# A change to a kernel

A Trainium2 kernel in raw Bass. Each change is traced through the code before it is run; then its result is given, and at the end why.

## The inputs

From the reference program:

~~~python
D_MODEL = 1024
BATCH = 1
SEQ = 512
DEPTH = 2
HEAD_DIM = 64
D_FF = 4 * D_MODEL
RMS_EPS = 1e-6
RWKV_HEADS = 8
RWKV_WIDTH = RWKV_HEADS * HEAD_DIM
RWKV_DECAY_LORA = 64
RWKV_A_LORA = 64
RWKV_GATE_LORA = 128
RWKV_GN_EPS = 6.4e-4
RWKV_SIZES = (RWKV_WIDTH, RWKV_WIDTH, RWKV_WIDTH, RWKV_DECAY_LORA, RWKV_A_LORA, RWKV_GATE_LORA)
RWKV_COLS = sum(RWKV_SIZES)
GDN_HEADS = 8
GDN_WIDTH = GDN_HEADS * HEAD_DIM
GDN_CONV = 4
GDN_CHUNK = 64
GDN_SIZES = (3 * GDN_WIDTH, GDN_HEADS, GDN_HEADS, GDN_WIDTH)
GDN_COLS = sum(GDN_SIZES)
EVEN_COLS = RWKV_COLS + GDN_COLS
EVEN_MIX_WIDTH = RWKV_WIDTH + GDN_WIDTH
DSA_HEADS = 8
DSA_KV_HEADS = 2
DSA_GROUP = DSA_HEADS // DSA_KV_HEADS
DSA_WIDTH = DSA_HEADS * HEAD_DIM
IDX_HEADS = 8
IDX_DIM = 64
DSA_TOPK_MAX = 256
DSA_Q_BLOCK = 128
MOBA_HEADS = 8
MOBA_WIDTH = MOBA_HEADS * HEAD_DIM
MOBA_BLOCK = 256
MOBA_TOPK = 3
MOBA_Q_BLOCK = 32
ODD_COLS = sum(ODD_SIZES)
ODD_MIX_WIDTH = DSA_WIDTH + MOBA_WIDTH
~~~

The reference program's inputs, by name, type and shape:

~~~text
x: float32 [1, 512, 1024]
norm1_g: float32 [2, 1024]
norm2_g: float32 [2, 1024]
mlp_w1: float32 [2, 1024, 4096]
mlp_w2: float32 [2, 4096, 1024]
ev_w_in: float32 [1, 1024, 3856]
ev_w_out: float32 [1, 1024, 1024]
rwkv_mu: float32 [1, 1792]
rwkv_w0: float32 [1, 512]
rwkv_w2: float32 [1, 64, 512]
rwkv_a0: float32 [1, 512]
rwkv_a2: float32 [1, 64, 512]
rwkv_g2: float32 [1, 128, 512]
rwkv_k_k: float32 [1, 512]
rwkv_k_a: float32 [1, 512]
rwkv_r_k: float32 [1, 8, 64]
rwkv_lnx_w: float32 [1, 512]
rwkv_lnx_b: float32 [1, 512]
gdn_conv_w: float32 [1, 4, 1536]
gdn_a_log: float32 [1, 8]
gdn_dt_bias: float32 [1, 8]
gdn_norm_w: float32 [1, 64]
od_w_in: float32 [1, 1024, 2888]
od_w_out: float32 [1, 1024, 1024]
dsa_q_norm: float32 [1, 64]
dsa_k_norm: float32 [1, 64]
idx_k_ln_w: float32 [1, 64]
idx_k_ln_b: float32 [1, 64]
moba_q_norm: float32 [1, 64]
moba_k_norm: float32 [1, 64]
~~~

## The kernel

This version passes the check below. Parts that the changes do not touch are left out, as marked.

~~~python
from contextlib import ExitStack, contextmanager
import numpy as np
import concourse.bass as bass
from concourse import mybir
F32 = mybir.dt.float32
F32R = mybir.dt.float32r
I32 = mybir.dt.int32
ALU = mybir.AluOpType
ACT = mybir.ActivationFunctionType
AX = mybir.AxisListType
P = 128
SEQ = 512
D = 1024
DFF = 4096
HD = 64
KT = D // P
TT = SEQ // P
W = SEQ
NH = 8
PAIRS = NH // 2
# ... lines 21 to 24 left out
UW = 256
USLOT = UW + NH
LEVELS = 6
RMS_EPS = 1e-6
# ... lines 29 to 64 left out
def trunk_kernel(nc, a, out):
    ctx = ExitStack()
    with ctx:
        def sem(name):
            return ctx.enter_context(nc.semaphore(name))
        ARENA, PARTS = 53000, 28224
        X_HI, PW_HI, X_LO = 6696, 12968, 46760
        with nc.sbuf_tensor("below_x_hi", [P, X_HI], F32), nc.sbuf_tensor("x_hi", [P, KT, W], F32R) as PH, \
                nc.sbuf_tensor("below_pw", [P, PW_HI - X_HI - KT * W], F32), \
                nc.sbuf_tensor("pw_hi", [P, 3, KT, P], F32R) as PWH, nc.sbuf_tensor("pw_lo", [P, 3, KT, P], F32R) as PWL:
            pass
        lower = ctx.enter_context(nc.sbuf_tensor("lower", [P, PARTS], F32))
        with nc.sbuf_tensor("below_x_lo", [P, X_LO - PARTS], F32), nc.sbuf_tensor("x_lo", [P, KT, W], F32R) as PL:
# ... lines 78 to 82 left out
        AH, AL, HL, HH = (parts(n_, 1, KT, W)[:, 0] for n_ in ("a_hi", "a_lo", "h_lo", "h_hi"))
        WHB, WLB = (ctx.enter_context(nc.sbuf_tensor(n_, [P, 2, KT * USLOT], F32R)) for n_ in ("w_hi", "w_lo"))
        ps = ctx.enter_context(nc.psum_tensor("ps", [P, 8, 512], F32))
        bank = [ps[:, i, :] for i in range(8)]
# ... lines 87 to 99 left out
        def wide(x):
            return x.rearrange("p n w -> p (n w)")
        XT = grid(carve(KT * W), KT, W)
        o_const = carve(4 * P)
        CONST = flat(o_const, 4 * P)
        IDENT, ONES, HEADS2, INCL = (flat(o_const + i * P, P) for i in range(4))
# ... lines 106 to 123 left out
        BETA, GLOG, GTMP, GCUM = by_chunk(NH), by_chunk(NH), by_chunk(NH), by_chunk(NH)
# ... lines 125 to 128 left out
        NMEAN, VAR, RSTD, UNUSED = small(NH), small(16), small(16), small(4)
# ... lines 130 to 143 left out
        RKV, GQKV = grid(o_rkv, 12, W), grid(o_gqkv, 12, W)
# ... lines 145 to 149 left out
        XIN = grid(o_gqkv, TT, D)
        PR, PR2 = flat(o_z, P), flat(o_z + P, P)
        SQ = [None] + [grid(o_ring + 4 * W, KT, W)] * 3
# ... lines 153 to 158 left out
        RS = [flat(carve(W), W)] + [flat(o_ring + 12 * W, W)] * 3
        JUNK, DIAG, ABF = flat(o_g, D), flat(o_bon, W), flat(o_gqkv + 8 * W, W)
        SQ_KK, SQ_GQ = [SQ_KKS[:, c * W:(c + 1) * W] for c in range(4)], [Z[:, c, :] for c in range(4)]
        SQ_GK = [WA, GD, G2, LW2]
        HALVES = (slice(0, HD), slice(HD, P))
# ... lines 164 to 192 left out
        RAW = flat(o_ht, 2 * KT * USLOT).rearrange("p (s k n) -> p s k n", s=2, k=KT)
# ... lines 194 to 200 left out
        o_bias = PARTS
        BIASW = P * TT * (TT + 1) // 2
        BIAS = grid(o_bias, 2, BIASW)
        o_att = o_bias + 2 * BIASW
        SQ1, SQK = [grid(o_att, 4, W), grid(o_att + 4 * W, 4, W)], grid(o_att + 9 * W, 2, W)
        RT = grid(o_att, 4, W)
        o_wh1, o_wl1 = PARTS + 4 * KT * W + KT * USLOT, PARTS + 4 * KT * W + 3 * KT * USLOT
        PT = [[grid(o_att, TT, W), grid(o_att + TT * W, TT, W)], [grid(o_wh1, TT, W), grid(o_wl1, TT, W)]]
        assert o_att + (2 * TT + 3) * W <= PARTS + 2 * KT * W
        ZB = [grid(o, 2, W) for o in (o_att + 2 * TT * W, o_ring + 16 * W, o_ring + 18 * W, o_score,
                                      o_score + 2 * W)]
        assert o_score + 4 * W <= PARTS
        NZ = len(ZB)
        PV = [L1[:, 20, :], flat(o_att + (2 * TT + 2) * W, W)]
        RB = DIST
        RSW = [flat(o_score + 4 * W + i * P, P) for i in range(3)]
        assert o_score + 4 * W + 3 * P <= PARTS
        OUTT = grid(work, TT, D)
        at = dict(norm1=0, norm2=16, mu=32, w0=46, a0=50, k_k=54, k_a=58, r_k=62, lnx_w=66,
# ... lines 220 to 222 left out
        def pc(name, i):
            return PC[:, at[name] + i:at[name] + i + 1]
# ... lines 225 to 228 left out
        bank_filled, bank_read = sem("bank_filled"), sem("bank_read")
# ... lines 230 to 244 left out
              for c in range(4)]
        tiles += [("GV0", 0, GDN_QKV + 1024, P)] + [("GV1", c, GDN_QKV + 1152 + c * P, P) for c in range(3)]
        tiles += [("Z", c, GDN_Z + c * P, P) for c in range(4)]
# ... lines 248 to 254 stand in the diff
        q_fin = 287
        VIW = P + NH
        u_out, u_mlp = [0, 48], [4, 52]
        u_ikv, u_iq, u_kv, u_dq, u_mq, u_mk, u_mv = 36, 37, 39, 40, 42, 44, [46, 47]
        (dma_gain, dma_par, dma_late, dma_out, ident, consts, squares, rms, h_ready, topk_rounds,
         pads_zero, lora_shifted, lora_act, conv_out, conv_used, kk_ready, sq_grp, rs_grp, bonus_in, gate_in, gate_ln,
         glog_ready, gcum_ready, l0_dve, l0_act, mix_ready, h1_ready, h_hi, h_lo, mix_hi, mix_lo, hi_ready,
         lo_ready, h1_sq, h1_hi, sq_sum, p_filled, pw_hi, pw_lo, p_hi, p_lo, token_sq, diag_ready) = (sem(n) for n in (
             "dma_gain dma_par dma_late dma_out ident consts squares rms h_ready topk_rounds "
             "pads_zero lora_shifted lora_act conv_out conv_used kk_ready sq_grp rs_grp bonus_in gate_in gate_ln "
             "glog_ready gcum_ready l0_dve l0_act mix_ready h1_ready h_hi h_lo mix_hi mix_lo hi_ready "
             "lo_ready h1_sq h1_hi sq_sum p_filled pw_hi pw_lo p_hi p_lo token_sq diag_ready").split())
        dma_x, p_read = [sem("dma_x0"), sem("dma_x1")], [sem("p_read_dve"), sem("p_read_act")]
        pr_full = [sem("pr_full0"), sem("pr_full1")]
        raw_full = [sem("raw_full0"), sem("raw_full1")]
# ... lines 270 to 278 left out
             "r_kk r_lt r_rbm r_kd r_mkv r_x1 r_ks r_u r_y r_rs e_state e_og e_oc "
             "e_sqg e_sqr e_var e_ln e_rstd e_on r_tr r_tg").split())
# ... lines 281 to 290 stand in the diff
        LAG = 2
        VALUES, SUMS = 7, 6
        def slope(b, p):
            return float(np.float32(2.0) ** np.float32(-0.5 * (2 * (b % PAIRS * 2 + p) + b // PAIRS + 1)))
# ... lines 295 to 301 stand in the diff
        ev, od = a["ev_w_in"][0], a["od_w_in"][0]
        def raw_count(u):
            return 16 * (u // 2 + 1) + (48 if u >= (u_ikv, u_kv)[u % 2] else 0)
        def unit_cols(u):
            return USLOT if u == u_ikv else UW
        def as_f32(x):
# ... lines 308 to 318 stand in the diff
        @block.sync
        def _(sp):
            def rows(dst, vec):
                sp.dma_start(dst, vec).then_inc(dma_par, 16)
# ... lines 323 to 398 left out
            for i in (1, 3):
                sp.wait_ge(fin_dve, i // 2 + 1)
                sp.dma_start(out[0, i * P:(i + 1) * P, 512:D], OUTT[:, i, 512:D]).then_inc(dma_out, 16)
            sp.wait_ge(dma_out, 16 * 2 * TT)
        @block.tensor
        def _(pe):
            def take(q, dyn=0):
                if q >= 8:
                    pe.wait_ge(bank_read, dyn + (q - 7))
                return bank[q % 8]
# ... lines 409 to 422 stand in the diff
                    if waits is not None:
                        waits[0](k)
                    pe.matmul(o, wh, xh, start=(i_ == 0), stop=False)
                    pe.matmul(o, wl, xh, start=False, stop=False)
                for i_, (k, wh, wl, xh, xl) in enumerate(pairs):
                    if waits is not None:
                        waits[1](k)
                    mm = pe.matmul(o, wh, xl, start=False, stop=(i_ == n_ - 1))
                return mm
# ... lines 432 to 441 left out
            def first_tiles():
# ... lines 443 to 449 left out
                for u in range(2):
                    for k in range(KT):
                        pe.wait_ge(p_read[0], p_reads(pq["x"] + k))
                        mm = pe.matmul(o[u], PWH[:, u, k, :], PL[:, k, :], start=False, stop=(k == KT - 1))
# ... lines 454 to 460 left out
            for k in range(KT):
# ... lines 462 to 464 left out
                for i in range(TT):
                    mm = pe.transpose(o[:, i * P:(i + 1) * P], XIN[:, i, k * P:(k + 1) * P], IDENT)
# ... lines 467 to 470 left out
            for i in range(TT):
                mm = pe.matmul(o[:, i * P:(i + 1) * P], ONES, DIAG[:, i * P:(i + 1) * P], start=True, stop=True)
# ... lines 473 to 481 left out
            for i in range(TT):
                mm = pe.transpose(o[:, 16 * i:16 * i + 16], ABF[0:16, i * P:(i + 1) * P], IDENT[0:16, 0:16])
# ... lines 484 to 502 left out
            for part in HALVES:
                for i, rows in enumerate(HALVES):
                    mm = pe.matmul(o[part, 64 + 32 * i:96 + 32 * i], HEADS2[:, rows], wide(GLOG),
# ... lines 506 to 527 left out
            def turn(b, src, done):
                for j in range(PAIRS):
                    mm = pe.transpose(bank[b][:, j * P:(j + 1) * P], src[:, j, :], IDENT)
# ... lines 531 to 533 left out
            def head_products(s, b, lhs, span, done):
                two = span.rearrange("p (a n) -> p a n", a=2)
                for j in range(PAIRS):
                    for k, first in ((0, 0), (1, 0), (0, 1), (1, 1)):
# ... lines 538 to 540 left out
                        mm = pe.matmul(ps[HALVES[k], b + p, j * P:(j + 1) * P].rearrange("p (a t) -> p a t", a=2),
# ... lines 542 to 632 left out
            def state_sums(s, k, reads_above=True):
# ... lines 634 to 636 left out
                def outer(b, lhs, rhs, start):
                    for j in range(PAIRS):
                        for p in range(2):
                            mm = pe.matmul(ps[HALVES[p], b, j * HD:(j + 1) * HD], lhs[part, j, p, :],
# ... lines 641 to 648 left out
            def half_added(k, b, mats, vals):
                part = HALVES[k]
                for h_ in range(NH):
                    j, q = h_ // 2, h_ % 2
                    mm = pe.matmul(ps[part, b, h_ * HD:(h_ + 1) * HD], mats[part, j, q, :], vals[part, j, q, :],
# ... lines 654 to 731 left out
            keep_busy(bank[3], 1)
# ... lines 733 to 735 left out
            pe.wait_ge(bank_read, Q0)
            pe.sem_inc(bank_filled, Q0)
            def split_unit(u, q, xh, xl, dyn_u=0, dyn_q=0, waits=None, ks=tuple(range(KT))):
                pe.wait_ge(lo_ready, dyn_u + (u + 1))
                for b in range(2):
                    cols = slice(b * P, (b + 1) * P)
# ... lines 742 to 750 stand in the diff
                    pe.wait_ge(bank_read, 48 + q_m2[1] + max(k, 3) + 1)
                    if half == 1 and b == 0:
                        pe.wait_ge(fin_act, TT)
                    for i in range(TT):
                        mm = pe.transpose(bank[(q_m2[1] + i) % 8][:, b * P:(b + 1) * P],
# ... lines 756 to 761 stand in the diff
                        split_unit(u_mlp[l] + v, q_m1[l] + 2 * v, AH, AL, i * 8, i * 16)
                    hidden = (lambda k: pe.wait_ge(h1_hi, i * 8 + (32 * l + k + 1)),
                              lambda k: pe.wait_ge(h1_ready, i * 8 + (32 * l + 4 + k + 1)))
                    for v in range(4):
                        split_unit(u_mlp[l] + 4 + v, q_m2[l] + 2 * v, HH, HL, i * 8, i * 16,
                                   hidden if v == 0 else None)
                n, u = 2 * l + 1, u_mlp[l]
# ... lines 769 to 775 stand in the diff
                        pe.matmul(o[:, :], w_low(u)[:, k, cols], AH[:, k, :], start=False, stop=False)
                pe.wait_ge(sq_sum, sums_to(n + 1))
                pe.matmul(sums[:, :], ONES, SQ[n][:, 0, :], start=True, stop=True).then_inc(bank_filled, 1)
# ... lines 779 to 801 stand in the diff
                for b in range(2):
                    cols = slice(b * P, (b + 1) * P)
                    products(take(q_m2[l] + 6 + b, 48)[:, :],
                             [(k, w_high(u)[:, k, cols], w_low(u)[:, k, cols], HH[:, k, :], HL[:, k, :])
                              for k in range(KT)]).then_inc(bank_filled, 1)
                    turned_tiles(1, range(2) if b == 0 else range(2, 4))
            def projected(l, xh, xl, waits, ks):
                for v in range(4):
                    split_unit(u_out[l] + v, q_out[l] + 2 * v, xh, xl, waits=waits if v == 0 else None, ks=ks)
# ... lines 811 to 832 stand in the diff
                products(take(q)[:, :], [(k, w_high(u)[:, k, cols], w_low(u)[:, k, cols], HH[:, k, :], HL[:, k, :])
                                         for k in range(KT)]).then_inc(bank_filled, 1)
            def mv(v):
                u = u_mv[v]
                pe.wait_ge(lo_ready, u + 1)
                for i in range(TT):
                    token_major(take(q_mv[v * TT + i])[:, 0:UW], i, w_high(u)[:, :, 0:UW],
                                w_low(u)[:, :, 0:UW])\
                        .then_inc(bank_filled, 1)
            def index_products(i):
                for hh in range(NH):
                    p, j = hh % 2, hh // 2
                    pe.matmul(take(q_idx[(i - 1) * NH + hh])[:, 0:P * (i + 1)],
                              L1[p * HD:(p + 1) * HD, 16 + j, i * P:(i + 1) * P],
                              L1[p * HD:(p + 1) * HD, 20, 0:P * (i + 1)],
# ... lines 848 to 854 stand in the diff
            pe.wait_ge(n_used, 1)
            pe.wait_ge(bank_read, q_iq[3] + 1)
# ... lines 857 to 860 left out
            def head_sums(n, q, x):
                pe.wait_ge(n_sq, n)
                for t in range(x.shape[1]):
                    pe.matmul(take(q + t)[:, :], HEADS2, x[:, t, :], start=True, stop=True)\
                        .then_inc(bank_filled, 1)
            for v in range(2):
                split_unit(u_dq + v, q_dq[2 * v], HH, HL)
# ... lines 868 to 888 left out
            def turned(n):
                i, rows, wdt = rows_of(n)
                for p in range(2):
# ... lines 892 to 894 left out
                    for s in range(i + 1):
                        mm = pe.transpose(bank[4 + p][:, s * P:(s + 1) * P],
                                          ZB[n % NZ][:, p, s * P:(s + 1) * P], IDENT)
                    mm.then_inc(at_t, 1)
            def values(b):
# ... lines 900 to 903 left out
                for s in range(TT):
                    for p in range(2):
                        mm = pe.matmul(bank[VALUES][p * HD:(p + 1) * HD, s * P:W],
# ... lines 907 to 910 left out
            def row_sums(n):
# ... lines 912 to 915 left out
                mm = pe.transpose(bank[SUMS][:, rows], RSW[n % 3], IDENT)
# ... lines 917 to 935 left out
        def _(act):
            t = Tally(act, act_step)
            def filled(q, dyn=0):
                act.wait_ge(bank_filled, dyn + (q + 1))
            def src(q):
                return bank[q % 8]
            for i, name in enumerate(("norm1_g", "norm2_g")):
                act.dma_start(PR[16 * i:16 * i + 16, :], a[name].rearrange("l (c p) -> (l c) p", p=P))\
                   .then_inc(dma_gain, 16)
            act.dma_start(XIN[:, :, 512:D], x_rows[:, :, 512:D]).then_inc(dma_x[1], 16)
            def norm(n, ready, between=lambda k: None):
# ... lines 947 to 955 stand in the diff
                act.activation(RS[n], src(q_norm[n])[:, :], ACT.Ln, bias=RMS_EPS, scale=1.0 / D)\
                   .then_inc(bank_read, 1)
                act.wait_ge(bank_read, q_norm[n] + 1)
                act.activation(RS[n], RS[n], ACT.Exp, scale=-0.5).then_inc(rms, 1)
            def weight_hi(u, dyn=0, q_done=None, dyn_q=0):
                act.wait_ge(raw_full[u % 2], dyn + raw_count(u))
                if q_done is not None:
# ... lines 963 to 972 stand in the diff
                if u >= 3:
                    act.wait_ge(p_filled, tile_q[u - 3] + 1)
                act.activation(PWH[:, u % 3, :, 0:w], PRAW[:, u % 2, :, 0:w], ACT.Copy).then_inc(pw_hi, 1)
            def inverse_norm(name, squared):
                q = pq[name]
                for c in range(4):
                    act.wait_ge(p_filled, q + c + 1)
                    act.activation(squared[c], bank[(q + c) % 8], ACT.Ln, bias=1e-6).then_inc(p_read[1], 1)
                act.wait_ge(p_read[1], p_reads(q + 3))
                for c in range(4):
                    last = act.activation(squared[c], squared[c], ACT.Exp, scale=-0.5)
# ... lines 984 to 1126 left out
            def turned_out(s):
                rows = slice(s * P, (s + 1) * P)
                act.wait_ge(f_tr, s + 1)
                for j in range(4):
                    last = act.activation(R[:, j, rows], bank[6][:, j * P:(j + 1) * P], ACT.Identity,
                                          bias=pc("lnx_b", j), scale=pc("lnx_w", j))
# ... lines 1133 to 1194 left out
            def norm_and_weights(l, n):
                def between(k):
                    if k % 2 == 1:
                        weight_hi(u_out[l] + k // 2 + 2, q_done=q_out[l] + k)
                norm(n, q_out[l], between)
            def mlp(l):
                def quarter(i, units):
                    for v in range(8):
                        if v < 4:
                            for b in (2 * v, 2 * v + 1):
                                sq = SQT[:, b % 4, :]
                                act.wait_ge(bank_read, i * 16 + (q_m1[l] + b + 1))
                                act.activation(sq, sq, ACT.Square).then_inc(h1_sq, 1)
                                act.wait_ge(h1_sq, i * 8 + (32 * l + b + 1))
                                act.activation(HH[:, b, :], sq, ACT.Copy).then_inc(h1_hi, 1)
                        if v < units:
# ... lines 1211 to 1242 stand in the diff
            for b in range(2):
                evacuate(q_iq[b], 16 + b)
            weight_hi(u_iq + 2, q_done=q_iq[1])
            def mv(v):
                for i in range(TT):
                    q = q_mv[v * TT + i]
                    filled(q)
                    act.activation(VALL[:, i, 512 + v * UW:512 + (v + 1) * UW],
                                   src(q)[:, 0:UW], ACT.Copy).then_inc(bank_read, 1)
            def inverse_rms(q, x):
                for c in range(x.shape[1]):
                    filled(q + c)
                    act.activation(x[:, c, :], src(q + c)[:, :], ACT.Ln, bias=RMS_EPS,
                                   scale=1.0 / HD).then_inc(bank_read, 1)
# ... lines 1257 to 1352 left out
        def _(dve):
            t = Tally(dve, dve_step)
            mul, add, sub = ALU.mult, ALU.add, ALU.subtract
            def filled(q, dyn=0):
                dve.wait_ge(bank_filled, dyn + (q + 1))
            def src(q):
                return bank[q % 8]
# ... lines 1360 to 1371 left out
                dve.scalar_tensor_tensor(out=PL[:, k, :], in0=o, scalar=pc("norm1", k), in1=as_f32(PH[:, k, :]),
                                         op0=mul, op1=sub).then_inc(p_read[0], 1)
# ... lines 1374 to 1391 left out
            def convolved(name, c, i):
                q, o = normed(name, c)
                dst = GQKV[:, i, :]
# ... lines 1395 to 1424 left out
            for i, col in enumerate((DQN, MQN)):
                half = slice(i * PAIRS, (i + 1) * PAIRS)
# ... lines 1427 to 1478 left out
            dve.scalar_tensor_tensor(out=wide(GQ), in0=wide(GQ), scalar=float(HD) ** -0.5,
                                     in1=wide(Z), op0=mul, op1=mul)
# ... lines 1481 to 1488 left out
            def gated_inputs():
                for c in range(4):
                    q = pq["Z"] + c
# ... lines 1492 to 1507 stand in the diff
                y = x[part, s, :].rearrange("p (j q) -> p j q", q=2)
                return y.unsqueeze(3).broadcast_to([part.stop - part.start, PAIRS, 2, n])
# ... lines 1510 to 1708 left out
            last_mixed()
            for i, k in enumerate(MIXED):
                dve.wait_ge(mix_hi, i + 1)
# ... lines 1712 to 1718 stand in the diff
            def residual(l):
                n = 2 * l + 1
# ... lines 1721 to 1733 stand in the diff
                    dve.wait_ge(h1_ready, i * 8 + (32 * l + b + 1))
                    dve.scalar_tensor_tensor(out=SQT[:, b % 4, :], in0=src(q)[:, :], scalar=0.0, in1=RS[2 * l + 1],
                                             op0=ALU.max, op1=mul).then_inc(bank_read, 1)
                def hidden_lo(i, b):
                    dve.wait_ge(h1_hi, i * 8 + (32 * l + b + 1))
                    dve.tensor_tensor(HL[:, b, :], SQT[:, b % 4, :], as_f32(HH[:, b, :]), sub).then_inc(h1_ready, 1)
# ... lines 1740 to 1745 left out
                def add_out(i, k):
                    filled(q_m2[l] + k, i * 16)
                    dve.tensor_tensor(XT[:, k, :], XT[:, k, :], src(q_m2[l] + k)[:, :], add)\
                       .then_inc(bank_read, 1)
                with dve.Fori(0, 3) as i:
                    last(i)
# ... lines 1752 to 1764 stand in the diff
            dve.scalar_tensor_tensor(out=IK, in0=src(q_ikm)[:, :], scalar=-1.0 / HD, in1=IK,
                                     op0=mul, op1=add).then_inc(ik_centred, 1)
            dve.wait_ge(ik_centred, 1)
            dve.sem_inc(bank_read, 1)
            dve.wait_ge(n_rs, 1)
            t.link(dve.scalar_tensor_tensor(out=IK, in0=IK, scalar=pc2(LNW), in1=SQ1[0][:, 0, :],
                                            op0=mul, op1=mul))
            dve.tensor_scalar(IK, IK, pc2(LNB), None, add).then_inc(n_used, 1)
            u = 0
            for i in range(1, TT):
                for hh in range(NH):
                    wdt = P * (i + 1)
                    dve.wait_ge(bank_read, q_idx[u] + 1)
# ... lines 1778 to 1846 left out
            def inverse(n):
                cols = slice(n % 8 * 2, n % 8 * 2 + 2)
# ... lines 1849 to 1876 left out
        def _(pool):
# ... lines 1878 to 1949 left out
            for s in range(TT):
# ... lines 1951 to 1959 left out
                else:
                    rows = slice(s * P, (s + 1) * P)
                    for j in range(PAIRS):
                        pool.tensor_scalar(BON[:, j, rows], BON[:, j, rows], pc("lnx_b", j), None, ALU.add)\
# ... lines 1964 to 1967 left out
            def weight_lo(u, dyn=0):
                pool.wait_ge(hi_ready, dyn + (u + 1))
                w = unit_cols(u)
                pool.tensor_tensor(w_low(u)[:, :, 0:w], RAW[:, u % 2, :, 0:w],
                                   as_f32(w_high(u)[:, :, 0:w]), ALU.subtract)\
                    .then_inc(lo_ready, 1)
            def weights(first, last):
                with pool.Fori(0, (last - first) // 2) as i:
# ... lines 1976 to 1989 stand in the diff
                d = SCORE[:, i - 1, P * i:P * (i + 1)]
                pool.affine_select(out=d, in_=d, pattern=[[-1, P]], compare_op=ALU.is_ge,
                                   fill=CAUSAL_FILL, base=0, channel_multiplier=1).then_inc(idx_masked, 1)
            weight_lo(u_dq + 1)
            weights(u_mq, u_out[1])
            weight_lo(u_out[1])
# ... lines 1996 to 2034 left out
~~~

## The check

Each version is built for the chip and then run in the instruction-level simulator with its race detector on. The run must end, and the outputs must be finite and agree with the reference within bounds. A version can fail by a data race, a semaphore race, a deadlock, NaN or inf, wrong values, a read of memory that it has not written, or a refusal by the build. The simulator fills memory that was never written with NaN and refuses most reads of bytes that still belong to an earlier tile.

## Change 1, to the kernel above

~~~diff
--- before.py
+++ after.py
@@ -248,7 +248,7 @@
         tile_q = [pq[n_] + c for n_, c, _, _ in tiles]
         q_out, q_m1, q_m2 = [71, 214], [80, 223], [88, 231]
         q_norm = [None, 79, 144, 222]
-        q_ik, q_v, q_ikm, q_iq, q_ikv = 145, 146, 148, [149, 150, 152, 153], 151
+        q_v, q_ik, q_ikm, q_iq, q_ikv = [145, 147], 146, 148, [149, 150, 152, 153], 151
         q_idx, q_k = [154 + u + u // NH for u in range(3 * NH)], [162, 171]
         q_dq, q_k2n, q_mq, q_dqn = [180, 181, 182, 183], 184, [186, 187, 192, 193], 188
         q_mk, q_mqn, q_mv, q_mkn = [194, 195, 200, 201], 196, [202, 203, 204, 205, 210, 211, 212, 213], 206
@@ -281,10 +281,10 @@
         (inv_m, inv_q0, inv_x, inv_xm, inv_y, inv_t, inv_q, inv_done) = (sem(n) for n in (
             "inv_m inv_q0 inv_x inv_xm inv_y inv_t inv_q inv_done").split())
         LAST = LEVELS - 1
-        (n_sq, n_rs, n_used, ik_centred, dist_ready, idx_acc, idx_masked,
+        (n_sq, n_rs, n_used, ik_centred, dist_ready, idx_acc, idx_masked, half_filled, cols_added, half_ln,
          fin_turned, fin_act, fin_dve, r_rss, r_qs, bon_ready, at_qk, at_z, at_p, at_ri, at_t, at_rw, at_rs, at_rb, at_o, at_pv) = (
              sem(n) for n in (
-                 "n_sq n_rs n_used ik_centred dist_ready idx_acc idx_masked "
+                 "n_sq n_rs n_used ik_centred dist_ready idx_acc idx_masked half_filled cols_added half_ln "
                  "fin_turned fin_act fin_dve r_rss r_qs bon_ready at_qk at_z at_p at_ri at_t at_rw at_rs at_rb at_o at_pv").split())
         at_pt = [sem("at_pt_act"), sem("at_pt_dve")]
         STEPS = 2 * PAIRS * TT
@@ -295,7 +295,11 @@
         MIXED = (4, 5, 6, 7, 0, 1, 2, 3)
         LAST_OR, SPARE = 2, (2, 0)
         def sums_to(n):
-            return (0, 0, KT - 1, 2 * KT - 4, 3 * KT - 5)[n]
+            return (0, 0, KT - 1, 2 * KT - 2, 3 * KT - 3)[n]
+        def split_to(n):
+            return (0, 0, KT, 3 * KT)[n]
+        def squares_to(n):
+            return (0, 0, KT, 2 * KT + 4)[n]
         def rows_of(n):
             return n % TT, slice((n % TT) * P, (n % TT + 1) * P), P * (n % TT + 1)
         block = ctx.enter_context(nc.Block())
@@ -308,11 +312,16 @@
             return x.bitcast(F32)
         def packed(slots, u):
             w = unit_cols(u)
-            return slots[:, u % 2, 0:KT * w].rearrange("p (k n) -> p k n", k=KT)
+            slot = u % 2 if u < u_ikv else 1 - u % 2
+            return slots[:, slot, 0:KT * w].rearrange("p (k n) -> p k n", k=KT)
         def w_high(u):
             return packed(WHB, u)
         def w_low(u):
             return packed(WLB, u)
+        def packed_in(parts_):
+            return wide(parts_)[:, 0:KT * UW].rearrange("p (k n) -> p k n", k=KT)
+        def columns_of(half):
+            return slice(half * (W // 2), (half + 1) * (W // 2))
         x_rows = a["x"][0].rearrange("(t p) d -> p t d", p=P)
         def kmaj(w):
             return w.rearrange("(k p) n -> p k n", p=P)
@@ -409,14 +418,17 @@
             def keep_busy(o, n):
                 for _ in range(n):
                     pe.matmul(o, ONES, CONST, start=True, stop=True)
-            def norm(n):
-                o = take(q_norm[n])
-                pe.wait_ge(sq_sum, sums_to(n + 1))
-                pe.matmul(o[:, :], ONES, SQ[n][:, 0, :], start=True, stop=False)
+            def half_sums(half):
+                cols = columns_of(half)
+                o = take(q_norm[2]) if half == 0 else bank[q_norm[2] % 8]
+                if half == 1:
+                    pe.wait_ge(half_ln, 1)
+                pe.wait_ge(sq_sum, sums_to(3) - (2 if half == 0 else 0))
+                pe.matmul(o[:, cols], ONES, SQ[2][:, 0, cols], start=True, stop=False)
                 for k in range(KT - 2, KT):
-                    pe.wait_ge(squares, KT * (n - 1) + k + 1)
-                    mm = pe.matmul(o[:, :], ONES, SQ[n][:, k, :], start=False, stop=(k == KT - 1))
-                mm.then_inc(bank_filled, 1)
+                    pe.wait_ge(squares, squares_to(2) + 4 * half + k + 1)
+                    mm = pe.matmul(o[:, cols], ONES, SQ[2][:, k, cols], start=False, stop=(k == KT - 1))
+                mm.then_inc(half_filled if half == 0 else bank_filled, 1)
             def products(o, pairs, waits=None):
                 n_ = len(pairs)
                 for i_, (k, wh, wl, xh, xl) in enumerate(pairs):
@@ -742,9 +754,20 @@
                     products(take(q + b, dyn_q)[:, :],
                              [(k, w_high(u)[:, k, cols], w_low(u)[:, k, cols], xh[:, k, :], xl[:, k, :])
                               for k in ks], waits if b == 0 else None).then_inc(bank_filled, 1)
-            def normed_split(n):
-                return (lambda k: pe.wait_ge(h_hi, KT * (n - 1) + k + 1),
-                        lambda k: pe.wait_ge(h_lo, KT * (n - 1) + k + 1))
+            def half_tile(o, half, wh, wl, xh, xl, waits=None, between=None):
+                x_cols = columns_of(half)
+                for k in range(KT):
+                    if waits is not None:
+                        pe.wait_ge(h_hi, waits + k + 1)
+                    pe.matmul(o[:, x_cols], wh[:, k, :], xh[:, k, x_cols], start=(k == 0), stop=False)
+                    pe.matmul(o[:, x_cols], wl[:, k, :], xh[:, k, x_cols], start=False, stop=False)
+                if between is not None:
+                    between()
+                for k in range(KT):
+                    if waits is not None:
+                        pe.wait_ge(h_lo, waits + k + 1)
+                    mm = pe.matmul(o[:, x_cols], wh[:, k, :], xl[:, k, x_cols], start=False, stop=(k == KT - 1))
+                return mm
             def turned_tiles(half, tiles_):
                 for b in tiles_:
                     k = 4 * half + b
@@ -756,6 +779,21 @@
                                           XT[:, k, i * P:(i + 1) * P], IDENT)
                         if b == 3:
                             mm.then_inc(fin_turned, 1)
+            def by_halves():
+                u0 = u_mlp[0] + 6
+                for half in range(2):
+                    for v, (wh, wl) in enumerate(((w_high(u0), w_low(u0)), (packed_in(AH), packed_in(AL)))):
+                        if half == 0:
+                            pe.wait_ge(lo_ready, 24 + (u0 + v + 1))
+                        for b in range(2):
+                            q = q_m2[0] + 4 + 2 * v + b
+                            o = take(q, 48) if half == 0 else bank[q % 8]
+                            if half == 1:
+                                pe.wait_ge(cols_added, 2 * v + b + 1)
+                            cols = slice(b * P, (b + 1) * P)
+                            sums = (lambda: half_sums(0)) if half == 1 and v == 0 and b == 0 else None
+                            half_tile(o, half, wh[:, :, cols], wl[:, :, cols], HH, HL, between=sums)\
+                                .then_inc(half_filled if half == 0 else bank_filled, 1)
             def mlp(l):
                 def quarter(i, first):
                     for v in range(first, 4):
@@ -769,7 +807,7 @@
                 pe.wait_ge(lo_ready, u + 1)
                 sums, tile0, tile1 = take(q_norm[n]), take(q_m1[l]), take(q_m1[l] + 1)
                 for k in range(KT):
-                    pe.wait_ge(h_hi, KT * (n - 1) + k + 1)
+                    pe.wait_ge(h_hi, split_to(n) + k + 1)
                     for b, o in enumerate((tile0, tile1)):
                         cols = slice(b * P, (b + 1) * P)
                         pe.matmul(o[:, :], w_high(u)[:, k, cols], AH[:, k, :], start=(k == 0), stop=False)
@@ -779,23 +817,22 @@
                 for b, o in enumerate((tile0, tile1)):
                     cols = slice(b * P, (b + 1) * P)
                     for k in range(KT):
-                        pe.wait_ge(h_lo, KT * (n - 1) + k + 1)
+                        pe.wait_ge(h_lo, split_to(n) + k + 1)
                         mm = pe.matmul(o[:, :], w_high(u)[:, k, cols], AL[:, k, :], start=False,
                                        stop=(k == KT - 1))
                     mm.then_inc(bank_filled, 1)
                 quarter(0, 1)
-                if l == 0:
-                    with pe.Fori(1, 4) as i:
-                        quarter(i, 0)
-                    return
                 with pe.Fori(1, 3) as i:
                     quarter(i, 0)
                 for v in range(4):
                     split_unit(u_mlp[l] + v, q_m1[l] + 2 * v, AH, AL, 24, 48)
                 hidden = (lambda k: pe.wait_ge(h1_hi, 24 + (32 * l + k + 1)),
                           lambda k: pe.wait_ge(h1_ready, 24 + (32 * l + 4 + k + 1)))
-                for v in range(3):
+                for v in range(2 if l == 0 else 3):
                     split_unit(u_mlp[l] + 4 + v, q_m2[l] + 2 * v, HH, HL, 24, 48, hidden if v == 0 else None)
+                if l == 0:
+                    by_halves()
+                    return
                 turned_tiles(0, range(4))
                 u = u_mlp[l] + 7
                 pe.wait_ge(lo_ready, 24 + (u + 1))
@@ -811,22 +848,36 @@
                 mlp(l)
             projected(0, HH, HL, (lambda k: pe.wait_ge(mix_hi, MIXED.index(k) + 1),
                                   lambda k: pe.wait_ge(mix_lo, MIXED.index(k) + 1)), MIXED)
-            norm(2)
-            keep_busy(take(q_norm[2] + 1)[:, :], 5)
-            u = u_ikv
-            pe.wait_ge(lo_ready, u + 1)
-            products(take(q_ik)[:, :], [(k, w_high(u)[:, k, 0:P], w_low(u)[:, k, 0:P], HH[:, k, :],
-                                         HL[:, k, :]) for k in range(KT)], normed_split(2)).then_inc(bank_filled, 1)
             def token_major(o, i, wh, wl):
                 rows = slice(i * P, (i + 1) * P)
                 return products(o, [(k, HH[:, k, rows], HL[:, k, rows], wh[:, k, :], wl[:, k, :])
                                     for k in range(KT)])
-            for v in range(2):
-                o = take(q_v + v)
+            def index_key(half):
+                o = take(q_ik) if half == 0 else bank[q_ik % 8]
+                mm = half_tile(o, half, w_high(u_ikv)[:, :, 0:P], w_low(u_ikv)[:, :, 0:P], HH, HL,
+                               waits=split_to(2) + half * KT, between=(lambda: half_sums(1)) if half == 0 else None)
+                if half == 1:
+                    mm.then_inc(bank_filled, 1)
+            def value_tiles(v):
+                o = take(q_v[v])
                 for i in range(2):
-                    mm = token_major(o[:, i * VIW:(i + 1) * VIW], 2 * v + i, w_high(u)[:, :, P:USLOT],
-                                     w_low(u)[:, :, P:USLOT])
+                    mm = token_major(o[:, i * VIW:(i + 1) * VIW], 2 * v + i, w_high(u_ikv)[:, :, P:USLOT],
+                                     w_low(u_ikv)[:, :, P:USLOT])
                 mm.then_inc(bank_filled, 1)
+            def index_queries(half):
+                for b in range(2):
+                    cols = slice(b * P, (b + 1) * P)
+                    o = take(q_iq[b]) if half == 0 else bank[q_iq[b] % 8]
+                    mm = half_tile(o, half, w_high(u_iq)[:, :, cols], w_low(u_iq)[:, :, cols], HH, HL)
+                    if half == 1:
+                        mm.then_inc(bank_filled, 1)
+            pe.wait_ge(lo_ready, u_ikv + 1)
+            index_key(0)
+            value_tiles(0)
+            pe.wait_ge(lo_ready, u_iq + 1)
+            index_queries(0)
+            index_key(1)
+            value_tiles(1)
             def unit_tile(u, b, q):
                 cols = slice(b * P, (b + 1) * P)
                 pe.wait_ge(lo_ready, u + 1)
@@ -848,7 +899,7 @@
                               start=True, stop=True).then_inc(bank_filled, 1)
             pe.wait_ge(bank_read, q_ik + 1)
             pe.matmul(take(q_ikm)[:, :], HEADS2, L1[:, 20, :], start=True, stop=True).then_inc(bank_filled, 1)
-            split_unit(u_iq, q_iq[0], HH, HL)
+            index_queries(1)
             pe.wait_ge(n_sq, 1)
             pe.matmul(take(q_ikv)[:, :], HEADS2, SQ1[0][:, 0, :], start=True, stop=True).then_inc(bank_filled, 1)
             split_unit(u_iq + 1, q_iq[2], HH, HL)
@@ -947,9 +998,8 @@
                 for k in range(KT):
                     act.wait_ge(bank_read, ready + k + 1)
                     act.activation(SQ[n][:, k, :], XT[:, k, :], ACT.Square).then_inc(squares, 1)
-                    if n % 2 == 1:
-                        act.activation(AH[:, k, :], XT[:, k, :], ACT.Copy,
-                                       scale=pc("norm2", n // 2 * KT + k)).then_inc(h_hi, 1)
+                    act.activation(AH[:, k, :], XT[:, k, :], ACT.Copy,
+                                   scale=pc("norm2", n // 2 * KT + k)).then_inc(h_hi, 1)
                     between(k)
                 filled(q_norm[n])
                 act.wait_ge(bank_read, q_norm[n])
@@ -963,10 +1013,36 @@
                     filled(q_done, dyn_q)
                 w = unit_cols(u)
                 act.activation(w_high(u)[:, :, 0:w], RAW[:, u % 2, :, 0:w], ACT.Copy).then_inc(hi_ready, 1)
-            def h_split(n):
+            def spare_hi():
+                u = u_mlp[0] + 7
+                act.wait_ge(raw_full[u % 2], 3 * 64 + raw_count(u))
+                filled(q_m1[0] + 7, 48)
+                act.activation(packed_in(AH), RAW[:, u % 2, :, 0:UW], ACT.Copy).then_inc(hi_ready, 1)
+            def h_split(half):
+                cols = columns_of(half)
                 for k in range(KT):
-                    act.wait_ge(h_ready, k + 1)
-                    act.activation(HH[:, k, :], SQ[n][:, k, :], ACT.Copy).then_inc(h_hi, 1)
+                    act.wait_ge(h_ready, half * KT + k + 1)
+                    act.activation(HH[:, k, cols], SQ[2][:, k, cols], ACT.Copy).then_inc(h_hi, 1)
+            def half_square(half, k):
+                cols = columns_of(half)
+                if half == 0:
+                    act.wait_ge(cols_added, k - 3)
+                else:
+                    act.wait_ge(bank_read, q_norm[2] - 8 + k + 1)
+                act.activation(SQ[2][:, k, cols], XT[:, k, cols], ACT.Square).then_inc(squares, 1)
+            def half_rms(half):
+                cols, o = columns_of(half), src(q_norm[2])
+                if half == 0:
+                    act.wait_ge(half_filled, 5)
+                    act.activation(RS[2][:, cols], o[:, cols], ACT.Ln, bias=RMS_EPS, scale=1.0 / D).then_inc(half_ln, 1)
+                else:
+                    filled(q_norm[2])
+                    act.wait_ge(bank_read, q_norm[2])
+                    act.activation(RS[2][:, cols], o[:, cols], ACT.Ln, bias=RMS_EPS, scale=1.0 / D).then_inc(half_ln, 1)
+                act.wait_ge(half_ln, half + 1)
+                if half == 1:
+                    act.sem_inc(bank_read, 1)
+                act.activation(RS[2][:, cols], RS[2][:, cols], ACT.Exp, scale=-0.5).then_inc(rms, 1)
             def tile_hi(u):
                 w = tiles[u][3]
                 act.wait_ge(pr_full[u % 2], 16 * (u // 2 + 1))
@@ -1211,32 +1287,49 @@
                             weight_hi(u_mlp[l] + 2 + v, i * 64, q_m1[l] + 2 * v + 1, i * 16)
                 with act.Fori(0, 3) as i:
                     quarter(i, 8)
-                quarter(3, 6)
+                quarter(3, 5 if l == 0 else 6)
             for k in MIXED:
                 act.wait_ge(mix_ready, 2 * TT - 1 if k >= 4 else 2 * TT)
                 act.activation(HH[:, k, :], (R if k < 4 else GQ)[:, k % 4, :], ACT.Copy).then_inc(mix_hi, 1)
             weight_hi(1)
             norm_and_weights(0, 1)
             mlp(0)
-            norm(2, q_norm[2] - 8,
-                 lambda k: weight_hi(u_ikv, q_done=q_norm[2] - 3) if k == 5 else
-                 act.activation(UNUSED, ONES[:, 0:4], ACT.Ln) if k == 6 else None)
-            h_split(2)
-            weight_hi(u_ikv + 1, q_done=q_norm[2] - 1)
+            spare_hi()
+            for k in range(4):
+                act.wait_ge(bank_read, q_norm[2] - 8 + k + 1)
+                act.activation(SQ[2][:, k, :], XT[:, k, :], ACT.Square).then_inc(squares, 1)
+            weight_hi(u_ikv, q_done=q_norm[2] - 5)
+            half_square(0, 4)
+            half_square(0, 5)
+            act.activation(UNUSED, ONES[:, 0:4], ACT.Ln)
+            half_square(0, 6)
+            half_square(0, 7)
+            half_rms(0)
+            half_square(1, 4)
+            h_split(0)
+            half_square(1, 5)
+            weight_hi(u_iq, q_done=q_norm[2] - 3)
+            half_square(1, 6)
+            act.activation(UNUSED, ONES[:, 0:4], ACT.Ln)
+            half_square(1, 7)
+            half_rms(1)
             def evacuate(q, tile):
                 filled(q)
                 act.activation(L1[:, tile, :], src(q)[:, :], ACT.Copy).then_inc(bank_read, 1)
-            evacuate(q_ik, 20)
-            for v in range(2):
-                filled(q_v + v)
+            def value_rows(v):
+                filled(q_v[v])
                 for i in range(2):
-                    vin = src(q_v + v)[:, i * VIW:i * VIW + P].rearrange("p (g d) -> p g d", g=2)
+                    vin = src(q_v[v])[:, i * VIW:i * VIW + P].rearrange("p (g d) -> p g d", g=2)
                     act.activation(VALL[:, 2 * v + i, 0:512].rearrange("p (g r d) -> p g r d", g=2, r=4),
                                    vin.unsqueeze(2).broadcast_to([P, 2, 4, HD]), ACT.Copy)
                 act.activation(IW[:, 2 * v:2 * v + 2, :],
-                               src(q_v + v)[:, 0:2 * VIW].rearrange("p (i c) -> p i c", i=2)[:, :, P:VIW],
+                               src(q_v[v])[:, 0:2 * VIW].rearrange("p (i c) -> p i c", i=2)[:, :, P:VIW],
                                ACT.Copy, scale=float(NH) ** -0.5).then_inc(bank_read, 1)
-            weight_hi(u_iq + 1, q_done=q_v + 1)
+            value_rows(0)
+            h_split(1)
+            evacuate(q_ik, 20)
+            value_rows(1)
+            weight_hi(u_iq + 1, q_done=q_v[1])
             act.wait_ge(ik_centred, 1)
             act.activation(SQ1[0][:, 0, :], L1[:, 20, :], ACT.Square).then_inc(n_sq, 1)
             act.wait_ge(bank_read, q_ikm + 1)
@@ -1492,16 +1585,17 @@
                     read0(dve.tensor_tensor(Z[:, c, :], filled0(q), RS[0], mul), q)
                 dve.wait_ge(p_read[1], sum(readers))
                 dve.sem_inc(bank_read, Q0)
-            def norm(n):
-                dst = SQ[n]
-                dve.wait_ge(rms, n + 1)
+            def normed_half(half):
+                cols = columns_of(half)
+                dve.wait_ge(rms, half + 3)
                 for k in range(KT):
-                    g = pc("norm1", (n // 2) * KT + k)
-                    dve.scalar_tensor_tensor(out=dst[:, k, :], in0=XT[:, k, :], scalar=g, in1=RS[n],
-                                             op0=mul, op1=mul).then_inc(h_ready, 1)
-                for k in range(KT):
-                    dve.wait_ge(h_hi, KT * (n - 1) + k + 1)
-                    dve.tensor_tensor(HL[:, k, :], dst[:, k, :], as_f32(HH[:, k, :]), sub).then_inc(h_lo, 1)
+                    dve.scalar_tensor_tensor(out=SQ[2][:, k, cols], in0=XT[:, k, cols], scalar=pc("norm1", KT + k),
+                                             in1=RS[2][:, cols], op0=mul, op1=mul).then_inc(h_ready, 1)
+            def low_half(half, ks):
+                cols = columns_of(half)
+                for k in ks:
+                    dve.wait_ge(h_hi, split_to(2) + half * KT + k + 1)
+                    dve.tensor_tensor(HL[:, k, cols], SQ[2][:, k, cols], as_f32(HH[:, k, cols]), sub).then_inc(h_lo, 1)
             def mask(m):
                 return m.unsqueeze(1).unsqueeze(1).broadcast_to([P, PAIRS, 2, HD])
             def per_head(x, s, n=HD, part=slice(0, P)):
@@ -1712,7 +1806,7 @@
                 dve.tensor_tensor(HL[:, k, :], (R if k < 4 else GQ)[:, k % 4, :], as_f32(HH[:, k, :]), sub)\
                    .then_inc(mix_lo, 1)
             def add_square(n, k):
-                dve.wait_ge(squares, KT * (n - 1) + k + 1)
+                dve.wait_ge(squares, squares_to(n) + k + 1)
                 if k > 1:
                     dve.wait_ge(sq_sum, sums_to(n) + k - 1)
                 dve.tensor_tensor(SQ[n][:, 0, :], SQ[n][:, 0, :], SQ[n][:, k, :], add).then_inc(sq_sum, 1)
@@ -1721,13 +1815,13 @@
                 for k in range(KT):
                     filled(q_out[l] + k)
                     dve.tensor_tensor(XT[:, k, :], XT[:, k, :], src(q_out[l] + k)[:, :], add).then_inc(bank_read, 1)
-                    dve.wait_ge(h_hi, KT * (n - 1) + k + 1)
+                    dve.wait_ge(h_hi, split_to(n) + k + 1)
                     dve.scalar_tensor_tensor(out=AL[:, k, :], in0=XT[:, k, :], scalar=pc("norm2", l * KT + k),
                                              in1=as_f32(AH[:, k, :]), op0=mul, op1=sub).then_inc(h_lo, 1)
                     if k > 0:
                         add_square(n, k)
             def mlp(l):
-                dve.wait_ge(rms, 2 * l + 2)
+                dve.wait_ge(rms, (2, 5)[l])
                 def relu(i, b):
                     q = q_m1[l] + b
                     filled(q, i * 16)
@@ -1752,13 +1846,46 @@
                     for k in range(KT):
                         add_out(i, k)
                 last(3)
-                for k in range(KT):
+                if l == 1:
+                    for k in range(KT):
+                        add_out(3, k)
+                    return
+                for k in range(4):
                     add_out(3, k)
-                    if l == 0 and 0 < k < KT - 2:
+                    if k > 0:
                         add_square(2, k)
+                def add_half(k, half):
+                    cols = columns_of(half)
+                    if half == 0:
+                        dve.wait_ge(half_filled, k - 3)
+                    else:
+                        filled(q_m2[0] + k, 48)
+                    dve.tensor_tensor(XT[:, k, cols], XT[:, k, cols], src(q_m2[0] + k)[:, cols], add)\
+                       .then_inc(cols_added if half == 0 else bank_read, 1)
+                def add_half_square(k, half):
+                    cols = columns_of(half)
+                    dve.wait_ge(squares, squares_to(2) + 4 * half + k + 1)
+                    dve.wait_ge(sq_sum, sums_to(2) + 3 + 2 * half + k - 4)
+                    dve.tensor_tensor(SQ[2][:, 0, cols], SQ[2][:, 0, cols], SQ[2][:, k, cols], add).then_inc(sq_sum, 1)
+                add_half(4, 0)
+                add_half(5, 0)
+                add_half_square(4, 0)
+                add_half(6, 0)
+                add_half_square(5, 0)
+                add_half(7, 0)
+                add_half(4, 1)
+                normed_half(0)
+                add_half(5, 1)
+                add_half_square(4, 1)
+                low_half(0, range(4))
+                add_half(6, 1)
+                add_half_square(5, 1)
+                low_half(0, range(4, KT))
+                add_half(7, 1)
+                normed_half(1)
+                low_half(1, range(KT))
             residual(0)
             mlp(0)
-            norm(2)
             IK = L1[:, 20, :]
             filled(q_ikm)
             dve.wait_ge(bank_read, q_ikm)
@@ -1976,14 +2103,21 @@
                     weight_lo(first, i * 2)
                     weight_lo(first + 1, i * 2)
             weights(0, 2)
-            weights(2, u_ikv)
+            weights(2, u_ikv - 2)
+            weight_lo(u_ikv - 2)
+            pool.wait_ge(hi_ready, u_ikv)
+            u = u_mlp[0] + 7
+            pool.tensor_tensor(packed_in(AL), RAW[:, u % 2, :, 0:UW], as_f32(packed_in(AH)), ALU.subtract)\
+                .then_inc(lo_ready, 1)
             t.link(pool.iota(DIST.bitcast(I32), [[-1, W]], base=W - P, channel_multiplier=1))
             t.link(pool.tensor_copy(DIST, DIST.bitcast(I32)))
             pool.affine_select(out=DIST, in_=DIST, pattern=[[-1, W]], compare_op=ALU.is_ge, fill=FAR,
                                base=W - P, channel_multiplier=1).then_inc(dist_ready, 1)
             for u in range(u_ikv, u_dq + 1):
-                if u == u_ikv + 1:
+                if u == u_iq:
                     pool.wait_ge(h_lo, 2 * KT)
+                if u == u_iq + 1:
+                    pool.wait_ge(h_lo, 3 * KT)
                 weight_lo(u)
             for i in range(1, TT):
                 pool.wait_ge(idx_acc, NH * i)
~~~

### Trace

1. Hunks in diff order.
- Bank sequence: `q_v` becomes `[145, 147]`, `q_ik` 146.
- New semaphores `half_filled`, `cols_added`, `half_ln`.
- `sums_to` is changed; `split_to` and `squares_to` are new.
- `packed` swaps the WHB/WLB slot for `u >= u_ikv`; `packed_in` places a weight unit in AH/AL; `columns_of` is new.
- PE: `half_sums`, `half_tile`, `by_halves`, tail of `mlp(0)`, then `index_key`, `value_tiles`, `index_queries`.
- ACT: `spare_hi`, half squares, `half_rms`, `h_split` by halves, a new order of weight conversions.
- DVE: `normed_half`, `low_half`, `add_half`, `add_half_square`.
- Pool: unit 35 goes to AL; two `h_lo` waits.

2. Do the square counts agree? `squares`: norm 1 gives 8, full tiles k=0..3 give 9..12, half 0 gives 13..16, half 1 gives 17..20. `squares_to(2)`=8 and `squares_to(3)`=20 match. `half_sums(0)` waits 15 and 16; `half_sums(1)` waits 19 and 20. `sq_sum`: 7, then full k=1..3 give 8..10, then (4,0), (5,0), (4,1), (5,1) give 11..14. `half_sums` waits 12 and 14, and `add_half_square` waits 10, 11, 12, 13. Layer 1 ends at 21 = `sums_to(4)`. Closed.

3. `h_hi` and `h_lo`: 8, then 16 and 24, matching `split_to` = 8 and 24. `rms`: 1, 2, halves 3 and 4, then 5; `normed_half` waits 3 and 4, `mlp` waits 2 and 5. Closed.

4. Do the bank counters stay in order? `by_halves` uses q 140..143 (banks 4..7). Half 0 signals `half_filled` 1..4, `half_sums(0)` signals 5. Half 1 raises `bank_filled` for 140..143, `half_sums(1)` for 144, `value_tiles(0)` for 145, `index_key(1)` for 146, `value_tiles(1)` for 147, then `q_ikm` 148 and `index_queries(1)` 149, 150. DVE raises `bank_read` to 144; `half_rms(1)` waits 144 and then makes it 145; ACT continues with 146, 147, 148. Ordered.

5. Can a half-bank read meet a PE write? PE restarts bank 4+j only after `pe.wait_ge(cols_added, 2 * v + b + 1)`, raised by the DVE read of that bank. For bank 0, `pe.wait_ge(half_ln, 1)` follows ACT's read. A second `start` clears written bits over the bank but not data, as the Trainium skill's PSUM page states, and the earlier half is already complete. No collision.

6. Is AH/AL free for unit 35? `spare_hi` waits `filled(q_m1[0] + 7, 48)`, the last product reading AH and AL. Its `raw_full[1]` count is 192 plus `raw_count(11)`. Pool waits `hi_ready` 36, writes AL and raises `lo_ready` to 36; PE waits 24+12=36. Closed.

7. HH columns 0:256 are overwritten by `h_split(0)` only after `half_filled` 5, which follows the half-0 products. Columns 256:512 wait for `rms` 4, after `bank_filled` 145. `token_major` with i=0,1 reads only columns 0:256. Closed.

8. Slot reuse near the swap. Unit 33 leaves slot 1 at q 139; unit 36 now takes slot 1 after `q_done=q_norm[2] - 5` = 139. Unit 34 leaves slot 0 at q 141; unit 37 takes slot 0 after 141. Unit 38 takes slot 1 after q 147; unit 39 takes slot 0 after 150. Closed here.

9. Could the new order hang? Pool's unit 37 waits `h_lo` 16. `low_half(0)` needs `add_half(6, 1)` and `add_half_square(5, 1)`, hence `squares` 18, issued before `weight_hi(u_iq)`. `index_key(0)` needs `half_sums(1)`, `squares` 20, and then ACT's half-1 squares, which need `bank_filled` 143 and DVE's steps up to `add_half(7, 1)`, `low_half(0)` and so `h_split(0)` among them. `h_split(1)` follows `value_rows(0)`, whose tile needs only half 0. No cycle in the printed lines.

10. Does anything else name the weight slots by address? Yes, and those lines are unchanged: `o_wh1, o_wl1 = PARTS + 4 * KT * W + KT * USLOT, PARTS + 4 * KT * W + 3 * KT * USLOT`. The four part buffers take 4*4096 elements from 28224, ending at 44608. WHB starts there with slots of 8*264=2112, so slot 1 starts at 46720 = `o_wh1`. WLB starts at 48832, slot 1 at 50944 = `o_wl1`. So `PT[1]` is `grid(o_wh1, TT, W)` and `grid(o_wl1, TT, W)`, 2048 elements over each slot 1.

11. Which unit occupies slot 1 during attention? Before the change, units 46 and 47 (`u_mv`) used slots 0 and 1, and unit 48 (`u_out[1]`) used slot 0. Slot 1 was then free for `PT[1]` until unit 49. Now `slot = u % 2 if u < u_ikv else 1 - u % 2` gives 46 slot 1, 47 slot 0, 48 slot 1. Unit 48, the first output-projection unit of layer 1, therefore shares its bytes with `PT[1]`.

12. Is unit 48 converted before attention, or could it come after? ACT's line for `weight_hi(48)` is left out. Pool runs `weights(u_mq, u_out[1])` and then a lone `weight_lo(u_out[1])`, waiting for `hi_ready` 49; the split of 48 from 49 fits one unit being prepared ahead and the other held until slot 1 is free. `norm_and_weights(1, 3)` converts only 50 and 51. Under that reading, PT writes in odd passes replace columns of both `w_high(48)` and `w_low(48)`, and `projected` later reads attention weights as the output matrix through `split_unit(u_out[l] + v, ...)`. No line of the diff moves `PT` or remakes unit 48.

13. Race or wrong numbers? The conversion's reads and writes of slot 1 would have to be unordered with the PT writes for a race. `PT` has two entries, which suggests alternation by pass, so `PT[1]` would first be written a pass later. If Pool then works in the attention steps, those steps order its `weight_lo(48)` before the PT write. The Pool and ACT lines of that part are left out, so a race on WHB/WLB slot 1 stays possible. Corruption of unit 48 follows in either case if it is converted first. The damaged bytes are finite attention values.

14. Remaining places. The three added semaphores come out of the 256 on the core, of which some are reserved. ACT and DVE operands are SBUF or PSUM and legal; Pool's new operands are SBUF only. The repeated UNUSED writes are on one engine, with ACT's own waits between them, such as `act.wait_ge(half_ln, half + 1)` in `half_rms`.

15. Ranking. The half-tile pipeline counts out. The fault met is the slot parity swap without moving `o_wh1`/`o_wl1`: layer 1's first output-projection unit would be overwritten by `PT[1]`. The forecast is finite wrong output values, with a data race on the same bytes as the alternative. The remaining doubt is the unseen moment of `weight_hi(48)`.

Verdict before the run: it gives wrong values (chance of passing: 17 in 100).

### Result

The version read memory that it had not written, or went out of bounds.

~~~text
RuntimeError: Attempt to read data for sbuf tensor w_hi (id: 19) accessed memory that's potentially conflicting with
  - upper (line 79, 
~~~

## Trying a fix

Steps 10 to 12 found it: the refused `w_hi` read is likely unit 48's in slot 1, and `upper`, where the cut message stops, likely carries `PT[1]` at 46720. `PT[1]` must follow unit 47 into slot 0, at 44608 and 48832, keeping the swap.

~~~diff
--- before.py
+++ after.py
@@ -205,5 +205,5 @@
         SQ1, SQK = [grid(o_att, 4, W), grid(o_att + 4 * W, 4, W)], grid(o_att + 9 * W, 2, W)
         RT = grid(o_att, 4, W)
-        o_wh1, o_wl1 = PARTS + 4 * KT * W + KT * USLOT, PARTS + 4 * KT * W + 3 * KT * USLOT
+        o_wh1, o_wl1 = PARTS + 4 * KT * W, PARTS + 4 * KT * W + 2 * KT * USLOT
         PT = [[grid(o_att, TT, W), grid(o_att + TT * W, TT, W)], [grid(o_wh1, TT, W), grid(o_wl1, TT, W)]]
         assert o_att + (2 * TT + 3) * W <= PARTS + 2 * KT * W
~~~

With `PT[1]` in slot 0 the old order returns: unit 47, then `PT[1]`, then unit 49, while unit 48 keeps slot 1. Each grid takes 2048 of 2112 elements, so neither spills. The risks are a left-out line that names a slot by address and layer 1's `mlp`, which the refusal probably hid; its printed counts (`rms` 5, `h_hi` 24, `sq_sum` 14) close. A pass is likely. Chance of passing: 86 in 100.

The patched version passed the check.

The pass confirms the move of `PT[1]` and bears out the forecast that layer 1's counts close; the patched version was not run on a chip. The patch cures the fault, adds no wait and keeps the whole change. The reader of the refused bytes and what `upper` spans remain readings of left-out lines, which the try marked as likely. The order of unit 47, `PT[1]` and unit 49 rests on left-out lines too. The printed code shows no other place to mend.

## Why change 1 failed

The deciding rule is the check's refusal to read bytes that belong to another tile, stated with the check. Before the change, parity protected these lines: `u % 2` put unit 48 in slot 0, and slot 1 was free for `PT[1]` after unit 47. A chip would likely be harmed too: by the code's own addresses, unit 48's weights would be overwritten by finite attention data.

The trace in hindsight. Steps 10 to 12 reached the cause. The step that missed the class is 13, with 15 repeating it: "Corruption of unit 48 follows in either case" was turned into finite wrong values. It assumed that the simulator lets a read through one tensor return bytes written through another. The check text says that it "refuses most reads of bytes that still belong to an earlier tile", and the printed lines reach one range in two ways: `WHB` is the tensor "w_hi", while `grid(o_wh1, TT, W)` reaches the same bytes by an offset from `PARTS`, not through `WHB`. A refused read comes before any comparison of values, so the class was open to view before the run.

Step 8's "Closed here" covered only weight units against one another; step 10 widened it correctly. The arithmetic of steps 10 and 11 recounts, and the pass of the patched version, which changes only those two offsets, bears it out.

Two slips leave the conclusions standing. In step 12, `weight_hi(u_out[l] + k // 2 + 2, q_done=q_out[l] + k)` runs for k = 1, 3, 5 and 7, so `norm_and_weights(1, 3)` converts units 50 to 53, not only 50 and 51; units 48 and 49 are still converted elsewhere. In step 9, "`bank_filled` 143" is the tile's index; the count that `filled(q_m2[0] + k, 48)` waits for at k = 7 is 144.

To carry over. When a change swaps which slot of a buffer an index uses, look for other tensors that reach the same bytes by a fixed offset, and recheck which slot is free while they write. Where reads through one tensor would reach bytes last written through another, expect this simulator to refuse most of them before values are compared.
